# A change to a kernel

A Trainium2 kernel in Tile. Each change is traced through the code before it is run; then its result is given, and at the end why.

## The inputs

From the reference program:

~~~python
D_MODEL = 1024
BATCH = 1
SEQ = 512
DEPTH = 2
DEC_BATCH = 8
DEC_SEQ = 1
PAST_LEN = 4096
PAGE_SIZE = 128
RET_HEADS = 4
RET_WIDTH = D_MODEL // 2
RET_DV = RET_WIDTH // RET_HEADS
RET_DK = RET_DV // 2
CONV_A_WIDTH = D_MODEL // 4
CONV_A_K = 31
CONV_C_WIDTH = D_MODEL - RET_WIDTH - CONV_A_WIDTH
CONV_C_K = 3
MIX_WIDTH = RET_WIDTH + CONV_A_WIDTH + CONV_C_WIDTH
IN_SPLITS = (RET_HEADS * RET_DK, RET_HEADS * RET_DK, RET_WIDTH, RET_WIDTH,
             CONV_A_WIDTH, CONV_A_WIDTH, CONV_C_WIDTH, CONV_C_WIDTH, CONV_C_WIDTH)
IN_WIDTH = sum(IN_SPLITS)
D_FF = ((8 * D_MODEL // 3 + 255) // 256) * 256
RET_CHUNK = 128
ROPE_BASE = 10000.0
EPS = 1e-6
kernel_name = "hybrid_retention_conformer_shortconv_decoder_step"
_drawn_inputs = setup_inputs
def setup_inputs(seed: int = 0) -> dict:
    key = jax.random.key(seed)
    ks = jax.random.split(key, 24)
    f32 = jnp.float32
    n = lambda k, shape, s: (jax.random.normal(k, shape, f32) * s)
    return {
        "x_prompt": n(ks[0], (BATCH, SEQ, D_MODEL), 1.0),
        "x_sample": n(ks[1], (DEC_BATCH, DEC_SEQ, D_MODEL), 1.0),
        "c_prompt": n(ks[2], (BATCH, D_MODEL), 1.0),
        "c_sample": n(ks[3], (DEC_BATCH, D_MODEL), 1.0),
        "state_ret": n(ks[4], (DEPTH, DEC_BATCH, RET_HEADS, RET_DK, RET_DV), 0.5),
        "state_conv_a": n(ks[5], (DEPTH, DEC_BATCH, CONV_A_K - 1, CONV_A_WIDTH), 0.5),
        "state_conv_c": n(ks[6], (DEPTH, DEC_BATCH, CONV_C_K - 1, CONV_C_WIDTH), 0.5),
        "ada_w": n(ks[7], (DEPTH, D_MODEL, 6 * D_MODEL), 0.5 * D_MODEL ** -0.5),
        "ada_b": n(ks[8], (DEPTH, 6 * D_MODEL), 0.01),
        "norm_pre_mix": 1.0 + n(ks[9], (DEPTH, D_MODEL), 0.05),
        "norm_post_mix": 1.0 + n(ks[10], (DEPTH, D_MODEL), 0.05),
        "norm_pre_ffn": 1.0 + n(ks[11], (DEPTH, D_MODEL), 0.05),
        "norm_post_ffn": 1.0 + n(ks[12], (DEPTH, D_MODEL), 0.05),
        "w_in": n(ks[13], (DEPTH, D_MODEL, IN_WIDTH), D_MODEL ** -0.5),
        "w_out": n(ks[14], (DEPTH, MIX_WIDTH, D_MODEL), MIX_WIDTH ** -0.5),
        "ret_gn_g": 1.0 + n(ks[15], (DEPTH, RET_WIDTH), 0.05),
        "conv_a_w": n(ks[16], (DEPTH, CONV_A_K, CONV_A_WIDTH), CONV_A_K ** -0.5),
        "conv_a_b": n(ks[17], (DEPTH, CONV_A_WIDTH), 0.01),
        "conv_a_ln_g": 1.0 + n(ks[18], (DEPTH, CONV_A_WIDTH), 0.05),
        "conv_a_ln_b": n(ks[19], (DEPTH, CONV_A_WIDTH), 0.01),
        "conv_c_w": n(ks[20], (DEPTH, CONV_C_K, CONV_C_WIDTH), CONV_C_K ** -0.5),
        "ffn_w1": n(ks[21], (DEPTH, D_MODEL, D_FF), D_MODEL ** -0.5),
        "ffn_w3": n(ks[22], (DEPTH, D_MODEL, D_FF), D_MODEL ** -0.5),
        "ffn_w2": n(ks[23], (DEPTH, D_FF, D_MODEL), D_FF ** -0.5),
    }
def setup_inputs(seed=0):
    import zlib
    import numpy as np
    out = dict(_drawn_inputs(seed))
    spreads = {}
    factors = {'norm_post_ffn': 2.734,
     'ret_gn_g': 4.195,
     'conv_a_b': 8.0,
     'conv_a_ln_g': 5.775,
     'conv_a_ln_b': 8.0}
    for name, (base, spread) in spreads.items():
        noise = np.random.default_rng([zlib.crc32(name.encode()), seed]).standard_normal(out[name].shape)
        drawn = base * np.exp(spread * noise) if base else spread * noise
        out[name] = __import__('jax').numpy.asarray(drawn.astype(out[name].dtype))
    for name, factor in factors.items():
        out[name] = (out[name] * factor).astype(out[name].dtype)
    return out
~~~

## The kernel

This version passes the check below. Parts that the changes do not touch are left out, as marked.

~~~python
import heapq
from contextlib import ExitStack
import concourse.bass as bass
import concourse.tile as tile
from concourse import mybir
from concourse._compat import with_exitstack
F32 = mybir.dt.float32
F32R = mybir.dt.float32r
AF = mybir.ActivationFunctionType
ALU = mybir.AluOpType
AX = mybir.AxisListType
PSUM = bass.MemoryType.PSUM
DEPTH = 2
D = 1024
KT = 8
T = 520
HW = 260
NP_ = 512
NB = 8
NF = 22
EPS = 1e-6
PAR = {}
# ... lines 23 to 27 left out
NPAR = _o
CON = {}
# ... lines 30 to 33 left out
NCON = _o
Q0, K0, V0, G0, AV0, AG0, CB0, CC0, CX0 = 0, 2, 4, 8, 12, 14, 16, 18, 20
class Bg:
    def __init__(self, gen):
        self.gen = gen
        self.done = False
        self.wake = 0.0
class Clock:
    def __init__(self):
        self.now = 0.0
        self.heap = []
        self.seq = 0
    def start(self, gen, delay=0.0):
        b = Bg(gen)
        self._push(b, delay)
        return b
    def _push(self, b, delay):
        b.wake = self.now + delay
        self.seq += 1
        heapq.heappush(self.heap, (b.wake, self.seq, b))
    def _step(self, b):
        try:
            d = next(b.gen)
            self._push(b, 0.0 if d is None else d)
        except StopIteration:
            b.done = True
    def adv(self, dt):
        self.now += dt
        while self.heap and self.heap[0][0] <= self.now:
            _, _, b = heapq.heappop(self.heap)
            if not b.done:
                self._step(b)
    def force(self, b, cond=None):
        while not b.done and not (cond and cond()):
            self.heap = [e for e in self.heap if e[2] is not b]
            heapq.heapify(self.heap)
            self._step(b)
@with_exitstack
def hybrid_decoder_kernel(ctx: ExitStack, tc: tile.TileContext, xT, cT, st_ret, st_ca, st_cc, ada0, ada_w, w_in, w_out,
# ... lines 73 to 75 left out
    V, S, G, PE = nc.vector, nc.scalar, nc.gpsimd, nc.tensor
    mult, add, sub = ALU.mult, ALU.add, ALU.subtract
    cp = ctx.enter_context(tc.tile_pool(name="cp", bufs=1))
    lp = ctx.enter_context(tc.tile_pool(name="lp", bufs=1))
    sp = ctx.enter_context(tc.tile_pool(name="sp", bufs=1))
    pp = ctx.enter_context(tc.tile_pool(name="pp", bufs=8, space=PSUM))
    ctx.enter_context(tc.manual_schedule())
    ck = Clock()
    uid = [0]
    def nm(s):
        uid[0] += 1
        return f"{s}{uid[0]}"
    def slot(dt=F32, shape=(128, 2, T)):
        return sp.tile(list(shape), dt, tag="s", bufs=22, name=nm("s"))
    def tmp():
        return sp.tile([128, HW], F32, tag="t", bufs=9, name=nm("t"))
    def bank():
        return pp.tile([128, 512], F32, tag="ps", name=nm("ps"))
    def mm(out, lhsT, rhs, start, stop, cost=0.0):
        PE.matmul(out, lhsT, rhs, start=start, stop=stop, skip_group_check=True)
        ck.now += cost
    def tr(out, in_, n):
        PE.transpose(out, in_, ident[:n, :n])
        ck.now += 0.2
    def dma(out, in_):
        nc.sync.dma_start(out=out, in_=in_)
    cin = cp.tile([128, KT, 9], F32, name="cin")
    dma(cin, cT)
    con = cp.tile([128, NCON], F32, name="con")
    dma(con, con_d)
    par = []
    for l in range(DEPTH):
        p = cp.tile([128, NPAR], F32, name=f"par{l}")
        dma(p, par_d[l])
        par.append(p)
    def cc(name):
        a, b = CON[name]
        return con[:, a:b]
    ident, cenx = cc("ident"), cc("cen")
    cen = cenx[:, 0:128]
    epsb = cp.tile([128, 1], F32, name="epsb")
    V.memset(epsb, EPS)
    dummy = cp.tile([128, 1], F32, name="dummy")
    sc = cp.tile([128, KT, 32], F32, name="sc")
    V.memset(sc, 0.0)
    S.activation(out=sc[:, :, 0:9], in_=cin, func=AF.Silu)
    one1024 = cp.tile([128, 128], F32, name="one1024")
    G.memset(one1024, 1.0 / 1024)
    one128 = cp.tile([128, 128], F32, name="one128")
    G.memset(one128, 1.0 / 128)
    one256 = cp.tile([128, 128], F32, name="one256")
    G.memset(one256, 1.0 / 256)
    sel = cp.tile([128, 512], F32R, name="sel")
    for h in range(4):
        V.tensor_copy(out=sel[:, h * 128:(h + 1) * 128], in_=ident[:, 32 * h:32 * h + 1].to_broadcast([128, 128]))
    def ars_table():
        S.activation(out=dummy, in_=epsb, func=AF.Abs_reciprocal_sqrt, bias=epsb)
    def silu_table():
        S.activation(out=dummy, in_=epsb, func=AF.Silu)
    X = cp.tile([128, KT, T], F32, name="X")
    def pr(l, name, i=None):
        a, b = PAR[name]
        return par[l][:, a:b] if i is None else par[l][:, a + i:a + i + 1]
    gneg = []
    for l in range(DEPTH):
        a, b = PAR["g_pre_mix"][0], PAR["ln_g"][1]
        g = cp.tile([128, b - a], F32, name=f"gneg{l}")
        V.tensor_scalar(out=g, in0=par[l][:, a:b], scalar1=-0.5, scalar2=None, op0=mult)
        gneg.append(g)
    def gn(l, name, i=None):
        a, b = PAR[name]
        o = PAR["g_pre_mix"][0]
        return gneg[l][:, a - o:b - o] if i is None else gneg[l][:, a - o + i:a - o + i + 1]
    modT = [cp.tile([128, 48, 9], F32, name=f"modT{l}") for l in range(DEPTH)]
    cf = [{n: cp.tile([128, KT, 9], F32, name=f"cf_{n}{l}") for n in ("Bm", "Am", "Bf", "Af")} for l in range(DEPTH)]
    def raw_tile():
        return sp.tile([128, 1024], F32, tag="raw", bufs=3, name=nm("raw"))
    def ada(l, g, gap):
        ps = None
        pend = None
        for k in range(KT + 1):
            nxt = None
            if k < KT:
                nxt = []
                for u in range(2):
                    r = slot(F32, (128, 1024))
                    c0 = g * 2048 + u * 1024
                    dma(r, ada_w[l, k * 128:(k + 1) * 128, c0:c0 + 1024])
                    nxt.append(r)
            if pend is not None:
                if ps is None:
                    ps = bank()
                for c in range(4):
                    mm(ps[32 * c:32 * c + 32, :], sc[:, k - 1, :], pend[c // 2][:, (c % 2) * 512:(c % 2) * 512 + 512],
                       k == 1, k == KT, 0.235)
            pend = nxt
            yield gap
        ms = slot()
        msf = ms.rearrange("p a b -> p (a b)")
        S.copy(out=msf[:, 0:512], in_=ps)
        yield 1.5
        pt = bank()
        for b in range(4):
            tr(pt[:, b * 128:(b + 1) * 128], msf[:, b * 128:(b + 1) * 128], 128)
        yield 0.5
        ab = pr(l, "ada_b")[:, g * 16:(g + 1) * 16]
        for c in range(4):
            V.tensor_tensor(
                out=modT[l][:, g * 16 + c * 4:g * 16 + c * 4 + 4, :],
                in0=pt.rearrange("p (b r) -> p b r", b=4)[:, :, c * 32:c * 32 + 9],
                in1=ab[:, c * 4:c * 4 + 4].unsqueeze(2).to_broadcast([128, 4, 9]), op=add)
    def coef(l, which, ms=slice(0, KT)):
        m = modT[l]
        n = ms.stop - ms.start
        if which in ("Bm", "Bf"):
            s0, gname = (8, "g_pre_mix") if which == "Bm" else (32, "g_pre_ffn")
            V.scalar_tensor_tensor(out=cf[l][which][:, ms, :], in0=m[:, s0 + ms.start:s0 + ms.stop, :], scalar=1.0,
                                   in1=gn(l, gname)[:, ms].unsqueeze(2).to_broadcast([128, n, 9]), op0=add, op1=mult)
        else:
            s0, gname = (16, "g_post_mix") if which == "Am" else (40, "g_post_ffn")
            V.tensor_tensor(out=cf[l][which], in0=m[:, s0:s0 + 8, :],
                            in1=gn(l, gname).unsqueeze(2).to_broadcast([128, KT, 9]), op=mult)
    def cols(h):
        return slice(h * HW, (h + 1) * HW)
    def npr(h):
        return HW if h == 0 else NP_ - HW
    def newton(ps_ap, y0, t2):
        S.activation(out=y0, in_=ps_ap, func=AF.Abs_reciprocal_sqrt, bias=epsb)
        yield 0.7
        V.tensor_tensor(out=t2, in0=y0, in1=y0, op=mult)
        V.scalar_tensor_tensor(out=t2, in0=ps_ap, scalar=EPS, in1=t2, op0=add, op1=mult)
        V.scalar_tensor_tensor(out=y0, in0=t2, scalar=-3.0, in1=y0, op0=add, op1=mult)
    class SumSq:
        def __init__(self):
            self.a = [None, None]
            self.n = 0
        def square(self, src):
            q = tmp()
            S.activation(out=q, in_=src, func=AF.Square)
            return q
        def accum(self, q):
            i = self.n % 2
            if self.a[i] is None:
                self.a[i] = q
            else:
                (V if i == 1 else G).tensor_tensor(out=self.a[i], in0=self.a[i], in1=q, op=add)
            self.n += 1
        def rstd(self, wait):
            yield wait
            V.tensor_tensor(out=self.a[1], in0=self.a[0], in1=self.a[1], op=add)
            yield 0.7
            ps = bank()
            mm(ps[:, :HW], one1024, self.a[1], True, True, 0.44)
            yield 0.3
            y0, t2 = self.a
            yield from newton(ps[:, :HW], y0, t2)
            self.r = y0
    def h_tile():
        return sp.tile([128, KT, 2, HW], F32R, tag="hh", bufs=2, name=nm("H"))
    def h_sample(l, H, r, B, sh0, ms):
        n = npr(1)
        w = ms.stop - ms.start
        Bt, md = cf[l][B], modT[l]
        us = tmp()
        us3 = us[:, 0:8 * w].rearrange("p (a b) -> p a b", a=w)
        V.tensor_tensor(out=us3, in0=X[:, ms, NP_:T], in1=Bt[:, ms, 1:9], op=mult)
        V.tensor_tensor(out=us3, in0=us3, in1=r[:, n:HW].unsqueeze(1).to_broadcast([128, w, NB]), op=mult)
        V.tensor_tensor(out=us3, in0=us3, in1=md[:, sh0 + ms.start:sh0 + ms.stop, 1:9], op=add)
        V.tensor_copy(out=H[:, ms, 0, n:HW], in_=us3)
        V.tensor_tensor(out=H[:, ms, 1, n:HW], in0=us3, in1=H[:, ms, 0, n:HW], op=sub)
    def h_u(l, h, H, r, B, sh0, m):
        n = npr(h)
        c0 = h * HW
        u = tmp()
        V.scalar_tensor_tensor(out=u[:, :n], in0=X[:, m, c0:c0 + n], scalar=cf[l][B][:, m, 0:1], in1=r[:, :n],
                               op0=mult, op1=mult)
        S.activation(out=H[:, m, 0, :n], in_=u[:, :n], func=AF.Identity, bias=modT[l][:, sh0 + m, 0:1])
        return u
    def h_lo(l, h, H, sh0, m, u):
        n = npr(h)
        V.scalar_tensor_tensor(out=H[:, m, 1, :n], in0=u[:, :n], scalar=modT[l][:, sh0 + m, 0:1],
                               in1=H[:, m, 0, :n], op0=add, op1=sub)
    def pre_h(l, h, H, r, B, sh0, prog):
        if h == 1:
            h_sample(l, H, r, B, sh0, slice(0, KT))
        us = {}
        for t in range(KT + 1):
            if t < KT:
                us[t] = h_u(l, h, H, r, B, sh0, t)
            if t:
                h_lo(l, h, H, sh0, t - 1, us.pop(t - 1))
                prog[0] = t
            yield 0.8
    def post_tile(l, h, r, A, Y, m):
        n = npr(h)
        c0 = h * HW
        z = tmp()
        V.scalar_tensor_tensor(out=z[:, :n], in0=Y[:, h, m, :n], scalar=cf[l][A][:, m, 0:1], in1=r[:, :n],
                               op0=mult, op1=mult)
        (G if m % 2 == 0 else V).tensor_tensor(out=X[:, m, c0:c0 + n], in0=X[:, m, c0:c0 + n], in1=z[:, :n], op=add)
    def post_sample(l, r, A, Y):
        n = npr(1)
        zs = tmp()
        zs3 = zs[:, 0:64].rearrange("p (a b) -> p a b", a=KT)
        V.tensor_tensor(out=zs3, in0=Y[:, 1, :, n:HW], in1=cf[l][A][:, :, 1:9], op=mult)
        V.tensor_tensor(out=zs3, in0=zs3, in1=r[:, n:HW].unsqueeze(1).to_broadcast([128, KT, NB]), op=mult)
        V.tensor_tensor(out=X[:, :, NP_:T], in0=X[:, :, NP_:T], in1=zs3, op=add)
    class Chain:
        def __init__(self, l, h, ss, A, Y, nxt):
            self.prog = [0]
            self.H = None
            self.bg = ck.start(self.run(l, h, ss, A, Y, nxt))
        def run(self, l, h, ss, A, Y, nxt):
            yield from ss.rstd(0.9)
            r = ss.r
            yield 0.0
            if h == 1:
                post_sample(l, r, A, Y)
            if nxt is None:
                for m in range(KT):
                    post_tile(l, h, r, A, Y, m)
                    if m % 2 == 1:
                        dma(yT[:, m - 1:m + 1, cols(h)], X[:, m - 1:m + 1, cols(h)])
                    yield 0.5
                return
            s2 = SumSq()
            q = {}
            for t in range(KT + 2):
                if t < KT:
                    post_tile(l, h, r, A, Y, t)
                if 0 <= t - 1 < KT:
                    q[t - 1] = s2.square(X[:, t - 1, cols(h)])
                if 0 <= t - 2:
                    s2.accum(q.pop(t - 2))
                yield 0.6
            yield from s2.rstd(0.6)
            nl, B, sh0 = nxt
            self.H = h_tile()
            yield from pre_h(nl, h, self.H, s2.r, B, sh0, self.prog)
        def need(self, k=KT - 1):
            ck.force(self.bg, lambda: self.prog[0] > k)
    specs = []
    def spec(src, n=8, tag="w"):
        specs.append((src, n, tag))
        return len(specs) - 1
    raws, units = {}, {}
    nraw, nunit = [0], [0]
    def ensure_raw(i):
        while nraw[0] <= min(i, len(specs) - 1):
            src, n, tag = specs[nraw[0]]
            r = raw_tile()
            dma(r[:, :n * 128], src)
            raws[nraw[0]] = r
            nraw[0] += 1
    wlive = [0]
    def free_unit(key):
        i = U[key]
        del units[i]
        if specs[i][2] == "w":
            wlive[0] -= 1
    def ensure_unit(i, must=0):
        while nunit[0] <= min(i, len(specs) - 1):
            j = nunit[0]
            _, n, tag = specs[j]
            if tag == "w":
                if wlive[0] == 4 and j > must:
                    return
                assert wlive[0] < 4
                wlive[0] += 1
            ensure_raw(j)
            raw = raws.pop(j)
            w = n * 128
            if tag == "w":
                hi = sp.tile([128, 1024], F32R, tag="w", bufs=8, name=nm("wh"))
                lo = sp.tile([128, 1024], F32R, tag="w", bufs=8, name=nm("wl"))
            else:
                hi, lo = slot(F32R, (128, 1024)), slot(F32R, (128, 1024))
            S.copy(out=hi[:, :w], in_=raw[:, :w])
            V.tensor_tensor(out=lo[:, :w], in0=raw[:, :w], in1=hi[:, :w], op=sub)
            units[j] = (hi, lo)
            nunit[0] += 1
            ensure_raw(j + 3)
    def mm3(ps, unit, j, hi, lo, first, last):
        w = slice(j * 128, (j + 1) * 128)
        mm(ps[:, :HW], unit[0][:, w], hi, first, False)
        mm(ps[:, :HW], unit[0][:, w], lo, False, False)
        mm(ps[:, :HW], unit[1][:, w], hi, False, last)
        ck.adv(0.3325)
    def split(dst_hi, dst_lo, src):
        S.copy(out=dst_hi, in_=src)
        V.tensor_tensor(out=dst_lo, in0=src, in1=dst_hi, op=sub)
    class Mixing:
        def __init__(self, l):
            self.l = l
            self.st = {}
            self.mix = [None] * 8
            self.sg = {}
            self.jobs = []
            self.mixjobs = {}
        def mixt(self, i):
            if self.mix[i] is None:
                self.mix[i] = slot(F32R)
            return self.mix[i]
        def go(self, gen, delay=0.0):
            b = ck.start(gen, delay)
            self.jobs.append(b)
            return b
        def begin(self):
            l = self.l
            self.ut, self.ba = [], []
            for t in range(2):
                s = slot(F32, (128, 1040))
                self.ut.append(s)
                b = s[:, 544:544 + 248].rearrange("p (b k) -> p b k", b=NB)
                self.ba.append(b)
                G.memset(s[:, 0:30], 0.0)
                dma(b[:, :, 0:30], st_ca[l, :, t])
            self.bc = lp.tile([128, 2, NB, 3], F32, tag="bc", name=nm("bc"))
            dma(self.bc[:, :, :, 0:2], st_cc[l])
            self.st["ua"] = slot()
        def begin_qk(self):
            self.rope = slot()
            dma(self.rope, rope_d)
        def begin_ret(self):
            self.dec = slot(F32, (128, 1040))
            dma(self.dec[:, 0:768], dec_d)
        def conv_a(self):
            l = self.l
            ua = self.st["ua"]
            for t in range(2):
# ... lines 406 to 422 left out
                if t == 0:
                    while "u1" not in self.st:
                        yield 0.5
                yield 1.0
            for h in range(2):
# ... lines 428 to 431 left out
                yield 1.2
                ps = bank()
                mm(ps[:, :HW], one256, s, True, True, 0.44)
                yield 0.8
                V.tensor_tensor(out=d, in0=d, in1=ps[:, :HW].unsqueeze(1).to_broadcast([128, 2, HW]), op=sub)
                yield 0.7
                q0, q1 = tmp(), tmp()
# ... lines 439 to 441 left out
                yield 2.2
                pv = bank()
                mm(pv[:, :HW], one256, q0, True, True, 0.44)
                yield 0.5
                yield from newton(pv[:, :HW], q0, q1)
                yield 0.8
                for t in range(2):
# ... lines 449 to 452 left out
                    yield 0.9
                    V.tensor_tensor(out=self.mixt(4 + t)[:, 1, cs], in0=d[:, t], in1=self.mixt(4 + t)[:, 0, cs], op=sub)
        def rope_job(self, which):
            src = self.st[which]
            c, s = self.rope[:, 0], self.rope[:, 1]
            x1, x2 = src[:, 0], src[:, 1]
            tt = slot()
            ro = slot()
            n = slot()
            for i in range(2):
                G.tensor_tensor(out=tt[:, 0], in0=x1, in1=s if i else c, op=mult)
                G.tensor_tensor(out=tt[:, 1], in0=x2, in1=c if i else s, op=mult)
                G.tensor_tensor(out=ro[:, i], in0=tt[:, 0], in1=tt[:, 1], op=add if i else sub)
                yield 4.0
                for h in range(4):
# ... lines 468 to 470 left out
        def ret(self):
            l, st = self.l, self.st
            while "qn" not in st or "kn" not in st:
                yield 0.5
            yield 2.0
# ... lines 476 to 479 left out
            ks = lp.tile([8, 256], F32, tag="ks", name=nm("ks"))
            vs = lp.tile([8, 512], F32, tag="vs", name=nm("vs"))
            qb = lp.tile([128, 2, NB, 2], F32, tag="qb", name=nm("qb"))
            G.memset(qb, 0.0)
            for j in range(2):
                pj = slice(64 * j, 64 * j + 64)
                G.tensor_copy(out=qb[pj, :, :, j], in_=qn[pj, :, NP_:T])
            qd = slot()
            for hp in range(2):
                G.tensor_tensor(out=qd[:, hp, 0:NP_].rearrange("p (c n) -> p c n", c=4),
                                in0=qn[:, hp, 0:NP_].rearrange("p (c n) -> p c n", c=4),
                                in1=rdec[:, hp].unsqueeze(1).to_broadcast([128, 4, 128]), op=mult)
            kt = slot(F32, (128, 4, 256))
            for c in range(4):
                cs = slice(c * 128, (c + 1) * 128)
# ... lines 495 to 594 left out
            SS = [slot(F32, (128, NB, 128)) for _ in range(2)]
            for hp in range(2):
                dma(SS[hp], st_ret[l, :, hp])
            for hp in range(2):
                bd = [slot(F32, (128, NB, 128)) for _ in range(2)]
                for j in range(2):
                    h = 2 * hp + j
# ... lines 602 to 605 left out
                for b2 in range(2):
                    ps = bank()
                    for j in range(2):
                        h = 2 * hp + j
# ... lines 610 to 615 left out
                dma(o_ret_s[l, :, hp], SS[hp])
            po = bank()
            for hp in range(2):
                for b in range(NB):
# ... lines 620 to 625 left out
            yield 0.5
            pd = bank()
            mm(pd[:, 0:32], cen, os[:, 0:32], True, True, 0.1)
            S.activation(out=os[:, 32:64], in_=pd[:, 0:32], func=AF.Square)
            yield 0.5
            pv = bank()
            mm(pv[:, 0:32], one128, os[:, 32:64], True, True, 0.1)
            yield from newton(pv[:, 0:32], os[:, 64:96], os[:, 96:128])
            for h in range(4):
                cs = slice(h * 8, h * 8 + 8)
                V.scalar_tensor_tensor(out=st["o"][h // 2][:, h % 2, NP_:T], in0=pd[:, cs], scalar=gn(l, "gn_g", h),
                                       in1=os[:, 64 + h * 8:72 + h * 8], op0=mult, op1=mult)
            yield 0.5
            while "gdone" not in st:
                yield 0.5
            for h in range(4):
# ... lines 642 to 644 left out
                yield 0.9
                V.tensor_tensor(out=self.mixt(h)[:, 1, :], in0=o, in1=self.mixt(h)[:, 0, :], op=sub)
                yield 0.6
        def oc(self, t, h, o):
            cs = cols(h)
            S.copy(out=self.mixt(6 + t)[:, 0, cs], in_=o)
            yield 0.5
            V.tensor_tensor(out=self.mixt(6 + t)[:, 1, cs], in0=o, in1=self.mixt(6 + t)[:, 0, cs], op=sub)
        def done(self, m, h, ps):
            l, st, sg = self.l, self.st, self.sg
            p = ps[:, :HW]
# ... lines 656 to 658 left out
            if AG0 <= m < AG0 + 2:
                s = tmp()
                S.activation(out=s, in_=p, func=AF.Sigmoid)
                sg[m - AG0, h] = s
            elif AV0 <= m < AV0 + 2:
                t = m - AV0
                s = sg.pop((t, h))
                V.tensor_tensor(out=self.ut[t][:, 30 + c0:30 + c0 + n], in0=ps[:, :n], in1=s[:, :n], op=mult)
                if h == 1:
                    V.tensor_tensor(out=self.ba[t][:, :, 30], in0=ps[:, n:HW], in1=s[:, n:HW], op=mult)
                    st[f"u{t}"] = 1
                    if t == 0:
                        self.go(self.conv_a(), 0.7)
            elif m < V0:
                w, i = ("q", m) if m < K0 else ("k", m - K0)
                if w not in st:
                    st[w] = slot()
                S.copy(out=st[w][:, i, cs], in_=p)
                if i == 1 and h == 1:
                    self.go(self.rope_job(w), 0.7)
            elif m < G0:
                i = m - V0
                if i == 0 and h == 0:
                    st["v"] = [slot(), slot()]
                    self.begin_ret()
                    self.go(self.ret())
                S.copy(out=st["v"][i // 2][:, i % 2, cs], in_=p)
                if i == 3 and h == 1:
                    st["vdone"] = 1
            elif m < AV0:
                i = m - G0
                if i == 0 and h == 0:
                    st["g"] = [slot(), slot()]
                S.activation(out=st["g"][i // 2][:, i % 2, cs], in_=p, func=AF.Silu)
                if i == 3 and h == 1:
                    st["gdone"] = 1
            elif m >= CX0:
                t = m - CX0
                s = tmp()
                S.copy(out=s, in_=p)
                sg["x", t, h] = s
            elif m >= CC0:
                t = m - CC0
                if t == 0 and h == 0:
                    st["z"] = slot()
                    st["zc"] = slot()
                    G.memset(st["z"][:, :, 0:2], 0.0)
                s = sg.pop(("x", t, h))
                z, bc = st["z"], self.bc
                V.tensor_tensor(out=z[:, t, 2 + c0:2 + c0 + n], in0=ps[:, :n], in1=s[:, :n], op=mult)
                if h == 1:
                    V.tensor_tensor(out=bc[:, t, :, 2], in0=ps[:, n:HW], in1=s[:, n:HW], op=mult)
                    w = lambda j: pr(l, "cc_w", t * 3 + j)
                    a, asm = st["zc"][:, t, 0:NP_], st["zc"][:, t, NP_:T]
                    V.tensor_scalar(out=a, in0=z[:, t, 0:NP_], scalar1=w(0), scalar2=None, op0=mult)
                    V.tensor_scalar(out=asm, in0=bc[:, t, :, 0], scalar1=w(0), scalar2=None, op0=mult)
                    for j in range(1, 3):
                        V.scalar_tensor_tensor(out=a, in0=z[:, t, j:j + NP_], scalar=w(j), in1=a, op0=mult, op1=add)
                        V.scalar_tensor_tensor(out=asm, in0=bc[:, t, :, j], scalar=w(j), in1=asm, op0=mult, op1=add)
                    dma(o_cc_p[l, :, t], z[:, t, 512:514])
                    dma(o_cc_s[l, :, t], bc[:, t, :, 1:3])
            else:
                t = m - CB0
                o = tmp()
                V.tensor_tensor(out=o, in0=p, in1=st["zc"][:, t, cs], op=mult)
                self.go(self.oc(t, h, o), 0.0)
    ORDER = [AG0, AV0, AG0 + 1, AV0 + 1, Q0, Q0 + 1, K0, K0 + 1, V0, V0 + 1, V0 + 2, V0 + 3,
             G0, G0 + 1, G0 + 2, G0 + 3, CX0, CC0, CX0 + 1, CC0 + 1, CB0, CB0 + 1]
    WLAG = 6
    FLAG = 3
    def y_tile():
        return sp.tile([128, 2, KT, HW], F32, tag="hh", bufs=2, name=nm("Y"))
    def evac_y(Y, ss, m, h, ps):
        if m == KT - 1:
            ss.accum(ss.square(ps[:, :HW]))
            S.copy(out=Y[:, h, m, :], in_=ps[:, :HW])
        else:
            S.copy(out=Y[:, h, m, :], in_=ps[:, :HW])
            ss.accum(ss.square(ps[:, :HW]))
    U = {}
    for l in range(DEPTH):
        for i, m in enumerate(ORDER):
            U["in", l, i] = spec(w_in[l, m], tag="s" if l and i in (4, 5) else "w")
        for m in range(KT):
            U["out", l, m] = spec(w_out[l, m], tag="w" if m < 4 else "s")
        for i in range(NF):
            t = "s" if i in (2, 3) else "w"
            U["w1", l, i] = spec(w1[l, i], tag=t)
            U["w3", l, i] = spec(w3[l, i], tag=t)
        for m in list(range(KT)) + [6]:
            for u in range(3):
                n = min(8, NF - 8 * u)
                key = ("w2", l, m, u) if ("w2", l, m, u) not in U else ("w2b", l, m, u)
                U[key] = spec(w2[l, m, :, u * 1024:u * 1024 + n * 128], n=n)
    def unit(key, ahead=2):
        i = U[key]
        ensure_unit(i)
        ensure_unit(i + ahead, i)
        return units[i]
    pieces = {}
    def load_piece(q):
        for kk in range(4):
            t = slot(F32, (128, 2, 4, 128))
            dma(t.rearrange("p a b c -> p (a b c)"), ada0[q, :, kk * 1024:(kk + 1) * 1024])
            pieces[q, kk] = t
    load_piece(0)
    for h in range(2):
        dma(X[:, :, cols(h)], xT[:, :, cols(h)])
    ensure_raw(0)
    load_piece(1)
    ensure_raw(1)
    load_piece(2)
    ensure_raw(2)
    load_piece(3)
    mixer = Mixing(0)
    mixer.begin()
    ada_ps = {}
    def ada_mm(q, kk):
        if q not in ada_ps:
            ada_ps[q] = bank()
        t = pieces.pop((q, kk))
        for e in range(2):
            k = 2 * kk + e
            for c in range(4):
                mm(ada_ps[q][32 * c:32 * c + 32, 0:128], sc[:, k, :], t[:, e, c, :], k == 0, k == KT - 1)
    def ada_fin(q):
        ms = tmp()
        S.copy(out=ms[:, 0:128], in_=ada_ps.pop(q)[:, 0:128])
        pt = bank()
        tr(pt[:, 0:128], ms[:, 0:128], 128)
        p3 = pt[:, 0:128].rearrange("p (j w r) -> p w j r", j=2, w=2)
        for w in range(2):
            ab = pr(0, "ada_b")[:, w * 8 + 2 * q:w * 8 + 2 * q + 2]
            V.tensor_tensor(out=modT[0][:, w * 8 + 2 * q:w * 8 + 2 * q + 2, :], in0=p3[:, w, :, 0:9],
                            in1=ab.unsqueeze(2).to_broadcast([128, 2, 9]), op=add)
        coef(0, "Bm", slice(2 * q, 2 * q + 2))
    H = [h_tile(), h_tile()]
    def h_pair(q):
        h_sample(0, H[1], rs[1], "Bm", 0, slice(2 * q, 2 * q + 2))
        us = {}
        for m in (2 * q, 2 * q + 1):
            for h in range(2):
                us[m, h] = h_u(0, h, H[h], rs[h], "Bm", 0, m)
        for m in (2 * q, 2 * q + 1):
            for h in range(2):
                h_lo(0, h, H[h], 0, m, us[m, h])
    for kk in range(4):
        ada_mm(0, kk)
    ars_table()
    rs = []
    for h in range(2):
        ss = SumSq()
        for m in range(KT):
            ss.accum(ss.square(X[:, m, cols(h)]))
        for _ in ss.rstd(0):
            pass
        rs.append(ss.r)
    ada_fin(0)
    h_pair(0)
    first = [(i, h) for i in range(3) for h in range(2)]
    accs = {}
    for j in range(3):
        ensure_unit(j)
    for q in range(4):
        if q < 3:
            ada_mm(q + 1, 0)
            ada_mm(q + 1, 1)
        for e in range(2):
            k = 2 * q + e
            for i, h in first:
                if k == 0:
                    accs[i, h] = bank()
                mm3(accs[i, h], units[U["in", 0, i]], k, H[h][:, k, 0, :], H[h][:, k, 1, :], k == 0, k == KT - 1)
            if q < 3:
                ada_mm(q + 1, 2 + e)
        if q < 3:
            ada_fin(q + 1)
            h_pair(q + 1)
    for i in range(3):
        free_unit(("in", 0, i))
    for i, h in first:
        mixer.done(ORDER[i], h, accs.pop((i, h)))
    def ada_job(l, gs, gap):
        for g in gs:
            yield from ada(l, g, gap)
    ada0_bg = ck.start(ada_job(0, (1, 2), 6.0), 5.0)
    chains = None
    def layer(l, H, mixer, chains):
        hneed = (lambda h, k: chains[h].need(k)) if chains else (lambda h, k: None)
        def hx(h):
            return chains[h].H if chains else H[h]
        def w_in_block(i, h):
            ps = bank()
            u = unit(("in", l, i))
            for k in range(KT):
                hneed(h, k)
                mm3(ps, u, k, hx(h)[:, k, 0, :], hx(h)[:, k, 1, :], k == 0, k == KT - 1)
            if h == 1:
                free_unit(("in", l, i))
            mixer.done(ORDER[i], h, ps)
        if l == 0:
            jobs = [(i, h) for i in range(3, 22) for h in range(2)]
        else:
            mixer.begin()
            jobs = [(i, h) for h in range(2) for i in range(WLAG)]
            jobs += [(i, h) for i in range(WLAG, 22) for h in range(2)]
        for i, h in jobs:
            if ORDER[i] == Q0 and h == 0:
                mixer.begin_qk()
            w_in_block(i, h)
        if l == 0:
            ck.force(ada0_bg)
        coef(l, "Am")
        coef(l, "Bf")
        coef(l, "Af")
        for b in mixer.jobs:
            ck.force(b)
        mix = mixer.mix
        korder = [4, 5, 0, 1, 2, 3, 6, 7]
        Y = y_tile()
        ars_table()
        ch = []
        for h in range(2):
            ss = SumSq()
            for m in range(KT):
                ps = bank()
                u = unit(("out", l, m), 7 if h else min(2, 7 - m))
                for i, k in enumerate(korder):
                    mm3(ps, u, k, mix[k][:, 0, cols(h)], mix[k][:, 1, cols(h)], i == 0, i == KT - 1)
                if h == 1:
                    free_unit(("out", l, m))
                evac_y(Y, ss, m, h, ps)
            ch.append(Chain(l, h, ss, "Am", Y, (l, "Bf", 24)))
        F = {}
        jobs = [(i, h) for h in range(2) for i in range(FLAG)]
        jobs += [(i, h) for i in range(FLAG, NF) for h in range(2)]
        bg = None
        for i, h in jobs:
            if i not in F:
                F[i] = slot(F32R)
            pss = []
            for n, w in enumerate(("w1", "w3")):
                ps = bank()
                u = unit((w, l, i))
                for k in range(KT):
                    ch[h].need(k)
                    mm3(ps, u, k, ch[h].H[:, k, 0, :], ch[h].H[:, k, 1, :], k == 0, k == KT - 1)
                pss.append(ps)
                if h == 1:
                    free_unit((w, l, i))
                if n == 0:
                    s, f = tmp(), tmp()
                    S.activation(out=s, in_=ps[:, :HW], func=AF.Silu)
            V.tensor_tensor(out=f, in0=pss[1][:, :HW], in1=s, op=mult)
            def fsplit(i=i, h=h, f=f):
                S.copy(out=F[i][:, 0, cols(h)], in_=f)
                yield 0.5
                V.tensor_tensor(out=F[i][:, 1, cols(h)], in0=f, in1=F[i][:, 0, cols(h)], op=sub)
            fb = ck.start(fsplit(), 0.5)
            if i == 4 and h == 1 and l == 0:
                bg = ck.start(ada_job(1, (0, 1, 2), 3.3))
        ck.force(fb)
        if bg:
            ck.force(bg)
            coef(1, "Bm")
        ars_table()
        Y = y_tile()
        ss = [SumSq(), SumSq()]
        last = l == DEPTH - 1
        jobs = [(m, h) for m in range(6) for h in range(2)] + [(6, 0), (7, 0), (7, 1), (6, 1)]
        cnt = [0, 0]
        out = [None, None]
        for m, h in jobs:
            ps = bank()
            for u in range(3):
                key = ("w2b" if (m, h) == (6, 1) else "w2", l, m, u)
                un = unit(key, 1)
                for k in range(8 * u, min(NF, 8 * u + 8)):
                    mm3(ps, un, k % 8, F[k][:, 0, cols(h)], F[k][:, 1, cols(h)], k == 0, k == NF - 1)
                if h == 1 or m == 6:
                    free_unit(key)
            cnt[h] += 1
            if cnt[h] == KT:
                q = ss[h].square(ps[:, :HW])
                ss[h].accum(q)
                S.copy(out=Y[:, h, m, :], in_=ps[:, :HW])
                out[h] = Chain(l, h, ss[h], "Af", Y, None if last else (l + 1, "Bm", 0))
            else:
                S.copy(out=Y[:, h, m, :], in_=ps[:, :HW])
                ss[h].accum(ss[h].square(ps[:, :HW]))
        return out
    for l in range(DEPTH):
        if l:
            mixer = Mixing(l)
        chains = layer(l, H, mixer, chains)
    for c in chains:
        ck.force(c.bg)
_OUTS = [("yT", (128, KT, T)), ("o_ret_p", (DEPTH, 128, 256)), ("o_ca_p", (DEPTH, 128, 2, 30)),
         ("o_cc_p", (DEPTH, 128, 2, 2)), ("o_ret_s", (DEPTH, 128, 2, NB, 128)), ("o_ca_s", (DEPTH, 128, 2, NB, 30)),
         ("o_cc_s", (DEPTH, 128, 2, NB, 2))]
def _constants():
# ... lines 960 to 962 left out
    def put(name, v):
        a, b = CON[name]
        con[:v.shape[0], a:b] = v
# ... lines 966 to 986 left out
    rope = np.stack([np.tile(np.cos(ang).astype(f), (4, 1)), np.tile(np.sin(ang).astype(f), (4, 1))], 1)
    return con, np.ascontiguousarray(rope), dec
def kernel(**inputs):
    import numpy as np
    import concourse.bacc as bacc
    from concourse.bass_utils import run_bass_kernel_spmd
    a = {k: np.asarray(v) for k, v in inputs.items()}
    L = DEPTH
    def fm(v, n):
        return np.swapaxes(v.reshape(v.shape[0], n, 128), 1, 2)
    xa = np.concatenate([a["x_prompt"][0], a["x_sample"][:, 0]], 0)
    ca = np.concatenate([a["c_prompt"], a["c_sample"]], 0)
    wi = a["w_in"]
    qk = []
    for s in (0, 256):
        w = wi[:, :, s:s + 256].reshape(L, D, 4, 2, 32)
        qk.append(np.swapaxes(w, 2, 3).reshape(L, D, 256))
    wi = np.concatenate(qk + [wi[:, :, 512:]], 2)
    def tiles(w):
        l, kk, m = w.shape
        return w.reshape(l, kk // 128, 128, m // 128, 128).transpose(0, 3, 2, 1, 4).reshape(l, m // 128, 128, kk)
# ... lines 1008 to 1013 left out
    ins = {
# ... lines 1015 to 1020 left out
        "ada_w": a["ada_w"],
        "w_in": tiles(wi),
        "w_out": tiles(a["w_out"]),
        "w1": tiles(a["ffn_w1"]),
        "w3": tiles(a["ffn_w3"]),
        "w2": tiles(a["ffn_w2"]),
        "par_d": par, "con_d": con, "rope_d": rope, "dec_d": dec,
    }
    nc = bacc.Bacc("TRN2", target_bir_lowering=False, num_devices=1)
    arrays, args = {}, []
    for name, v in ins.items():
        v = np.ascontiguousarray(v)
        arrays[f"in_{name}_dram"] = v
        args.append(nc.dram_tensor(f"in_{name}_dram", v.shape, mybir.dt.from_np(v.dtype), kind="ExternalInput").ap())
    for name, shape in _OUTS:
        args.append(nc.dram_tensor(f"{name}_dram", shape, F32, kind="ExternalOutput").ap())
    with tile.TileContext(nc) as tc:
        hybrid_decoder_kernel(tc, *args)
    r = run_bass_kernel_spmd(nc, [arrays], core_ids=[0]).results[0]
# ... lines 1040 to 1050 left out
~~~

## The check

Each version is built for the chip and then run in the instruction-level simulator with its race detector on. The run must end, and the outputs must be finite and agree with the reference within bounds. A version can fail by a data race, a semaphore race, a deadlock, NaN or inf, wrong values, a read of memory that it has not written, or a refusal by the build. The simulator fills memory that was never written with NaN and refuses most reads of bytes that still belong to an earlier tile. Tile gives a tile its slot at its first write; tiles of one tag take their slots in the order in which the code first writes them, while other ready work may be reordered; a deadlock over slots is found when the kernel is built.

## Change 1, to the kernel above

~~~diff
--- before.py
+++ after.py
@@ -223,7 +223,7 @@
         def rstd(self, wait):
             yield wait
             V.tensor_tensor(out=self.a[1], in0=self.a[0], in1=self.a[1], op=add)
-            yield 0.7
+            yield 1.0
             ps = bank()
             mm(ps[:, :HW], one1024, self.a[1], True, True, 0.44)
             yield 0.3
@@ -307,27 +307,28 @@
                     q[t - 1] = s2.square(X[:, t - 1, cols(h)])
                 if 0 <= t - 2:
                     s2.accum(q.pop(t - 2))
-                yield 0.6
-            yield from s2.rstd(0.6)
+                yield 0.75
+            yield from s2.rstd(1.0)
             nl, B, sh0 = nxt
             self.H = h_tile()
             yield from pre_h(nl, h, self.H, s2.r, B, sh0, self.prog)
         def need(self, k=KT - 1):
             ck.force(self.bg, lambda: self.prog[0] > k)
     specs = []
-    def spec(src, n=8, tag="w"):
-        specs.append((src, n, tag))
+    def spec(src, n=8, tag="w", eng=None):
+        specs.append((src, n, tag, eng or V))
         return len(specs) - 1
     raws, units = {}, {}
     nraw, nunit = [0], [0]
     def ensure_raw(i):
         while nraw[0] <= min(i, len(specs) - 1):
-            src, n, tag = specs[nraw[0]]
+            src, n, tag, _ = specs[nraw[0]]
             r = raw_tile()
             dma(r[:, :n * 128], src)
             raws[nraw[0]] = r
             nraw[0] += 1
     wlive = [0]
+    hht = [None]
     def free_unit(key):
         i = U[key]
         del units[i]
@@ -336,7 +337,7 @@
     def ensure_unit(i, must=0):
         while nunit[0] <= min(i, len(specs) - 1):
             j = nunit[0]
-            _, n, tag = specs[j]
+            _, n, tag, eng = specs[j]
             if tag == "w":
                 if wlive[0] == 4 and j > must:
                     return
@@ -348,11 +349,18 @@
             if tag == "w":
                 hi = sp.tile([128, 1024], F32R, tag="w", bufs=8, name=nm("wh"))
                 lo = sp.tile([128, 1024], F32R, tag="w", bufs=8, name=nm("wl"))
+            elif tag == "s":
+                hi, lo = slot(F32R, (128, 1024)), slot(F32R, (128, 1024))
             else:
-                hi, lo = slot(F32R, (128, 1024)), slot(F32R, (128, 1024))
+                e = int(tag[1])
+                if e == 0:
+                    hht[0] = sp.tile([128, 4, 1024], F32R, tag="hh", bufs=2, name=nm("wq"))
+                hi, lo = hht[0][:, 2 * e], hht[0][:, 2 * e + 1]
             S.copy(out=hi[:, :w], in_=raw[:, :w])
-            V.tensor_tensor(out=lo[:, :w], in0=raw[:, :w], in1=hi[:, :w], op=sub)
-            units[j] = (hi, lo)
+            def low(hi=hi, lo=lo, raw=raw, w=w, eng=eng):
+                eng.tensor_tensor(out=lo[:, :w], in0=raw[:, :w], in1=hi[:, :w], op=sub)
+                yield 0.0
+            units[j] = (hi, lo, ck.start(low(), 1.3))
             nunit[0] += 1
             ensure_raw(j + 3)
     def mm3(ps, unit, j, hi, lo, first, last):
@@ -724,8 +732,9 @@
                 self.go(self.oc(t, h, o), 0.0)
     ORDER = [AG0, AV0, AG0 + 1, AV0 + 1, Q0, Q0 + 1, K0, K0 + 1, V0, V0 + 1, V0 + 2, V0 + 3,
              G0, G0 + 1, G0 + 2, G0 + 3, CX0, CC0, CX0 + 1, CC0 + 1, CB0, CB0 + 1]
-    WLAG = 6
-    FLAG = 3
+    WLAG = 8
+    FLAG = 4
+    KGRP = 4
     def y_tile():
         return sp.tile([128, 2, KT, HW], F32, tag="hh", bufs=2, name=nm("Y"))
     def evac_y(Y, ss, m, h, ps):
@@ -738,22 +747,24 @@
     U = {}
     for l in range(DEPTH):
         for i, m in enumerate(ORDER):
-            U["in", l, i] = spec(w_in[l, m], tag="s" if l and i in (4, 5) else "w")
+            early = l and i < WLAG
+            U["in", l, i] = spec(w_in[l, m], tag="s" if early and i >= 4 else "w", eng=G if early else V)
         for m in range(KT):
             U["out", l, m] = spec(w_out[l, m], tag="w" if m < 4 else "s")
         for i in range(NF):
-            t = "s" if i in (2, 3) else "w"
-            U["w1", l, i] = spec(w1[l, i], tag=t)
-            U["w3", l, i] = spec(w3[l, i], tag=t)
-        for m in list(range(KT)) + [6]:
+            for n, w in enumerate((w1, w3)):
+                j = 2 * i + n
+                U[("w1", "w3")[n], l, i] = spec(w[l, i], tag="s" if j < 3 or j == 7 else "w", eng=G if 3 <= j < 8 else V)
+        for m in range(KT):
             for u in range(3):
                 n = min(8, NF - 8 * u)
-                key = ("w2", l, m, u) if ("w2", l, m, u) not in U else ("w2b", l, m, u)
-                U[key] = spec(w2[l, m, :, u * 1024:u * 1024 + n * 128], n=n)
+                U["w2", l, m, u] = spec(w2[l, m, :, u * 1024:u * 1024 + n * 128], n=n,
+                                        tag=f"q{u}" if m == 6 and u < 2 else "w")
     def unit(key, ahead=2):
         i = U[key]
         ensure_unit(i)
         ensure_unit(i + ahead, i)
+        ck.force(units[i][2])
         return units[i]
     pieces = {}
     def load_piece(q):
@@ -817,8 +828,7 @@
     h_pair(0)
     first = [(i, h) for i in range(3) for h in range(2)]
     accs = {}
-    for j in range(3):
-        ensure_unit(j)
+    fu = [unit(("in", 0, i), 0) for i in range(3)]
     for q in range(4):
         if q < 3:
             ada_mm(q + 1, 0)
@@ -828,7 +838,7 @@
             for i, h in first:
                 if k == 0:
                     accs[i, h] = bank()
-                mm3(accs[i, h], units[U["in", 0, i]], k, H[h][:, k, 0, :], H[h][:, k, 1, :], k == 0, k == KT - 1)
+                mm3(accs[i, h], fu[i], k, H[h][:, k, 0, :], H[h][:, k, 1, :], k == 0, k == KT - 1)
             if q < 3:
                 ada_mm(q + 1, 2 + e)
         if q < 3:
@@ -841,33 +851,34 @@
     def ada_job(l, gs, gap):
         for g in gs:
             yield from ada(l, g, gap)
-    ada0_bg = ck.start(ada_job(0, (1, 2), 6.0), 5.0)
     chains = None
     def layer(l, H, mixer, chains):
         hneed = (lambda h, k: chains[h].need(k)) if chains else (lambda h, k: None)
         def hx(h):
             return chains[h].H if chains else H[h]
-        def w_in_block(i, h):
-            ps = bank()
-            u = unit(("in", l, i))
+        def w_in_group(js, h):
+            if any(ORDER[i] == Q0 for i in js) and h == 0:
+                mixer.begin_qk()
+            pss = [bank() for _ in js]
+            us = [unit(("in", l, i), 0 if len(js) > 1 else 2) for i in js]
             for k in range(KT):
                 hneed(h, k)
-                mm3(ps, u, k, hx(h)[:, k, 0, :], hx(h)[:, k, 1, :], k == 0, k == KT - 1)
-            if h == 1:
-                free_unit(("in", l, i))
-            mixer.done(ORDER[i], h, ps)
+                for ps, u in zip(pss, us):
+                    mm3(ps, u, k, hx(h)[:, k, 0, :], hx(h)[:, k, 1, :], k == 0, k == KT - 1)
+            for i, ps in zip(js, pss):
+                if h == 1:
+                    free_unit(("in", l, i))
+                mixer.done(ORDER[i], h, ps)
         if l == 0:
-            jobs = [(i, h) for i in range(3, 22) for h in range(2)]
+            jobs = [([i], h) for i in range(3, 22) for h in range(2)]
         else:
             mixer.begin()
-            jobs = [(i, h) for h in range(2) for i in range(WLAG)]
-            jobs += [(i, h) for i in range(WLAG, 22) for h in range(2)]
-        for i, h in jobs:
-            if ORDER[i] == Q0 and h == 0:
-                mixer.begin_qk()
-            w_in_block(i, h)
-        if l == 0:
-            ck.force(ada0_bg)
+            jobs = [(list(range(KGRP)), 0)] + [([i], 0) for i in range(KGRP, WLAG)] + [([i], 1) for i in range(WLAG)]
+            jobs += [([i], h) for i in range(WLAG, 22) for h in range(2)]
+        ada_bg = ck.start(ada_job(l, (1, 2), 6.0), 5.0 if l == 0 else 40.0)
+        for js, h in jobs:
+            w_in_group(js, h)
+        ck.force(ada_bg)
         coef(l, "Am")
         coef(l, "Bf")
         coef(l, "Af")
@@ -882,7 +893,7 @@
             ss = SumSq()
             for m in range(KT):
                 ps = bank()
-                u = unit(("out", l, m), 7 if h else min(2, 7 - m))
+                u = unit(("out", l, m), 3 if h == 0 else (7 if m >= 4 else 10 - m))
                 for i, k in enumerate(korder):
                     mm3(ps, u, k, mix[k][:, 0, cols(h)], mix[k][:, 1, cols(h)], i == 0, i == KT - 1)
                 if h == 1:
@@ -899,7 +910,9 @@
             pss = []
             for n, w in enumerate(("w1", "w3")):
                 ps = bank()
-                u = unit((w, l, i))
+                u = unit((w, l, i), 2 if i >= FLAG or h else (1 if i >= 2 else 0))
+                if h and i < FLAG:
+                    ensure_unit(U["w3", l, FLAG], 0)
                 for k in range(KT):
                     ch[h].need(k)
                     mm3(ps, u, k, ch[h].H[:, k, 0, :], ch[h].H[:, k, 1, :], k == 0, k == KT - 1)
@@ -916,7 +929,7 @@
                 V.tensor_tensor(out=F[i][:, 1, cols(h)], in0=f, in1=F[i][:, 0, cols(h)], op=sub)
             fb = ck.start(fsplit(), 0.5)
             if i == 4 and h == 1 and l == 0:
-                bg = ck.start(ada_job(1, (0, 1, 2), 3.3))
+                bg = ck.start(ada_job(1, (0,), 12.0))
         ck.force(fb)
         if bg:
             ck.force(bg)
@@ -925,17 +938,17 @@
         Y = y_tile()
         ss = [SumSq(), SumSq()]
         last = l == DEPTH - 1
-        jobs = [(m, h) for m in range(6) for h in range(2)] + [(6, 0), (7, 0), (7, 1), (6, 1)]
+        jobs = [(m, h) for m in range(6) for h in range(2)] + [(6, 0), (7, 0), (6, 1), (7, 1)]
         cnt = [0, 0]
         out = [None, None]
         for m, h in jobs:
             ps = bank()
             for u in range(3):
-                key = ("w2b" if (m, h) == (6, 1) else "w2", l, m, u)
+                key = ("w2", l, m, u)
                 un = unit(key, 1)
                 for k in range(8 * u, min(NF, 8 * u + 8)):
                     mm3(ps, un, k % 8, F[k][:, 0, cols(h)], F[k][:, 1, cols(h)], k == 0, k == NF - 1)
-                if h == 1 or m == 6:
+                if h == 1:
                     free_unit(key)
             cnt[h] += 1
             if cnt[h] == KT:
~~~

### Trace

1. Hunks in order.
 - `rstd` waits 1.0, the chain loops 0.75 and `s2.rstd(1.0)`: emission times only.
 - `spec` gains `eng`. `ensure_raw` and `ensure_unit` unpack four fields.
 - `ensure_unit`: tags `q0`/`q1` place hi/lo in a [128,4,1024] tile of tag `hh`. The `lo` subtraction becomes a background job, 1.3 later, on V or G.
 - WLAG 8, FLAG 4, KGRP 4. Tags of `in`, `w1`, `w3`, `w2` change, and the `w2b` reload goes.
 - `unit` forces the low job; `fu` replaces the three ensures.
 - `w_in_group` opens 4 PSUM banks at once in layer 1. ada groups 1,2 of layer 1 move into layer 1.
 - Lookaheads change for `out`, `w1`/`w3`. The w2 tail becomes (6,0),(7,0),(6,1),(7,1).

2. Is `lo` always written before it is read? Every user obtains the pair through `unit` or `fu`, and `ck.force(units[i][2])` drives the generator to its end: the first step emits the subtraction, the second raises StopIteration. The defaults `hi=hi, lo=lo, raw=raw` bind the values. If `adv` already ran it, `b.done` is true. No matmul is emitted ahead of its `lo`.

3. Raw ring, 3 slots. `ensure_raw(j + 3)` now traces the DMA into raw j's slot before low j reads raw j. The tiles are distinct objects, so the new tile cannot take the slot until raw j's last accessor is done. The SP DMA waits for V or G. Overwriting is excluded; the question is a cycle. Copy j+3 on ScalarE needs low j, so a cycle needs four units ensured with none forced.
 - Layer 0, `fu`: ahead 0, each forced at once. At i=3, `unit` makes 3, 4, 5; their raws wait on lows 0..2, already emitted.
 - Layer 1 group: 0..3 each forced. `unit(4)` makes 4, 5, 6; raw 6 waits on low 3, emitted.
 - `out`, h=0, m=0, ahead 3: out0 and out1 exist from in21, so 2 and 3 are new.
 - w2: one new unit per call, with at least 6*0.3325 = 1.995 between calls, above 1.3.
 Never four pending.

4. SP is a single queue, so a blocked raw DMA also holds back DMAs behind it. Could V wait for such a DMA ahead of low j? ada's `r` is read only by TensorE one gap later; rope is read by G, much later. In `ret`, `dma(SS[hp], ...)` is followed by reads in omitted lines, lines 610 to 615 among them. If these run on V within 1.3 of an ensure, a cycle could form. If `ret` reaches this only in the final force, the last ensured units (out0 during in20, h=0, and out1 during in21, h=0) already have their lows. The omitted lines decide the exact time, so this remains a residual risk.

5. Counter `wlive`, limit 4. Layer 1: in 0..3 make 4. in 4..7 are `s`. At in 6, ahead 2 reaches in 8, which is `w` with j > must, and returns. h=1 frees 0..3, and in 8 is made at i=6. `out`, h=1: m=0..3 release four; m=4..7 with ahead 7 make w1/w3 indices 3, 4, 5, 6, again 4. Index 7 is `s`, made at w1 i=3, h=0. Index 8 with `must`=0 returns until index 3 is freed at h=1, i=1. w2: unit (6,2) plus (7,0..2) is 4, and the layer 1 spec beyond returns. The assertion holds.

6. Tag `s`, 22 slots. Output stage: mix 8, out 4..7 8, w1/w3 indices 0..2 6: exactly 22, after all mixer jobs were forced. F[0] then takes slots freed by earlier TensorE reads. FFN: F fills up to 22, while ada group 0 runs for about 9*12 = 108 after i=4, ending near i=14. 15 or 16 F plus at most 4 `r` fits. Units 0..2 and 7 are gone by i=3. Layer 1 start: F is dead; ut 2, ua 1, rope 1, early units 8, q and k 2 give 14. The rope jobs add 6, but in 4 to 7 are released between 34.6 and 42.6, and ada starts at 40. Later, the mixing carries ada's 2 resident and 4 transient slots, the load layer 0 also carries from 5 to 117. The `conv_a` and `ret` temporaries are partly omitted; the offset of `ret` from V0 is the same in both layers.

7. Forced ada in layer 1 ends near 152 against about 117 for the blocks, so more steps are drained while `ret` may hold slots. Each step still needs only 4, and pending slots there match layer 0's drain. No new peak follows.

8. Tag `hh`, 2 slots. wq is 4*1024*4 = 16384 bytes, below H's 8*2*260*4 = 16640, so no growth. Y takes one FFN H slot; wq, first written at (5,1) u=2 by the lookahead, takes the other; both H tiles have had their last matmul emitted. Chain 0 starts after (7,0) and writes its next H about 13.4 later. wq's last read is in (6,1), which ends at 7.3. H0 takes wq's slot. Chain 1 reads Y in `post_tile` before its `h_tile`, so H1 gets Y's. Closed by the order (6,1) before (7,1). `q1` reads `hht[0]` directly after `q0` set it, and offsets 0,1 and 2,3 do not overlap.

9. PSUM: four open group banks plus one for a chain and none for ada before 40 stay below 8. Each `first` matmul of a group clears its own bank only. Group order k-outer keeps start at k=0 and stop at k=7.

10. modT of layer 1: group 0 gives columns 0..15, enough for `Bm` (8..15) and shift 0. Groups 1,2 give 16..47, forced before `coef(l, "Am")`, `Bf`, `Af`; shift 24 is used later. Values are complete.

11. G's `lo`: SBUF operands only, so the PSUM ban is not touched. F32R output on GpSimd is new in the printed lines; the Trainium skill does not say it is refused, and TensorE input rounding is already supplied by the same dtype. `begin_qk` still precedes in 4, h=0. `mixer.done` for the group keeps AG before AV.

12. Weighing: values and space close. The riskiest new access is the raw DMA traced ahead of low j. Slot release closes the overwrite and at most three pending lows close the ScalarE cycle. What remains is a deadlock through the SP queue or a slot count in omitted lines. The forecast is a pass, with deadlock as the main alternative.

Verdict before the run: it passes the check (chance of passing: 70 in 100).

### Result

The version passed the check.

## Why change 1 passed

A near version read memory that it had not written, or went out of bounds:

~~~text
RuntimeError: Attempt to read data for sbuf tensor wl53_282 (id: 78) accessed memory that's uninitialized
~~~

From that version to this one:

~~~diff
--- before.py
+++ after.py
@@ -829,6 +829,5 @@
     first = [(i, h) for i in range(3) for h in range(2)]
     accs = {}
-    for j in range(3):
-        ensure_unit(j)
+    fu = [unit(("in", 0, i), 0) for i in range(3)]
     for q in range(4):
         if q < 3:
@@ -840,5 +839,5 @@
                 if k == 0:
                     accs[i, h] = bank()
-                mm3(accs[i, h], units[U["in", 0, i]], k, H[h][:, k, 0, :], H[h][:, k, 1, :], k == 0, k == KT - 1)
+                mm3(accs[i, h], fu[i], k, H[h][:, k, 0, :], H[h][:, k, 1, :], k == 0, k == KT - 1)
             if q < 3:
                 ada_mm(q + 1, 2 + e)
~~~

The easiest place to break is the low half of a weight unit. `ensure_unit` used to emit the `V.tensor_tensor` into `lo` inline. Now it registers `ck.start(low(), 1.3)`, so a `lo` tile can be handed out before any instruction that writes it has been emitted. `unit` closes this: `ck.force(units[i][2])` emits the subtraction before the pair is returned, and every later block obtains its pair there.

The first three units of layer 0 used to bypass `unit`, through `ensure_unit(j)` and `units[U["in", 0, i]]`. The near version kept those lines. Nothing between them and the first `mm3` runs the clock's heap, because `ck.adv(0.3325)` comes after the three matmuls. The matmul on `unit[1]` was therefore emitted before the write of `lo`. The message names `wl53_282`, a `lo` tile by its `wl` prefix. It does not name the reader; likely it is that first `mm3`. `fu = [unit(("in", 0, i), 0) for i in range(3)]` forces all three lows first.

The rule comes from the code and the message: Tile orders a read only after writes already emitted. In the passing kernel before the change, the same bypass was safe because of the inline subtraction.

The trace in hindsight. Step 2 decided it: every pair is forced before use, and the near run, which already forces in `unit`, shows that there, without `fu`, a `lo` is read before it is written.

Step 8 is false in "first written at (5,1) u=2 by the lookahead". At `(5, 0)`, u=2, `unit(key, 1)` already reaches the `q0` unit of m=6, which `wlive` does not gate. Both old H tiles are finished by then too, so its conclusion stands.

Step 4 rested on left-out lines around `dma(SS[hp], st_ret[l, :, hp])`, and step 6 partly on omitted `conv_a` and `ret` temporaries. The pass settles both doubts for the build and simulator. Step 11 left F32R output on GpSimd open; the build accepted it. The chip was not run.

To carry over. When an inline write becomes a job emitted later, list every path that fetches the tile, including direct lookups that bypass the accessor, and check that on each one the job has emitted its write, by a force or by the clock, before the first read is emitted.
